# Start-up of the input projections: splitting the first weight unit among the transposed-input splits, and starting its matmuls chunk by chunk

A Trainium2 kernel in raw Bass, reviewed for correctness before it was run.

## The reference

~~~python
import jax
import jax.numpy as jnp
from jax import lax
import numpy as np
D_MODEL = 1024
BATCH = 1
SEQ = 512
DEPTH = 1
RET_HEADS = 4
RET_DK = 256
RET_DV = 512
RET_QK = RET_HEADS * RET_DK
RET_V = RET_HEADS * RET_DV
RET_CHUNK = 128
ROPE_BASE = 10000.0
LRU_WIDTH = 1536
LRU_BLOCKS = 8
LRU_BLOCK = LRU_WIDTH // LRU_BLOCKS
CONV_WIDTH = 4
LRU_C = 8.0
N_GROUPS = 4
EXPERTS_PER_GROUP = 8
N_EXPERTS = N_GROUPS * EXPERTS_PER_GROUP
TOP_K = 2
D_EXPERT = 512
MOE_ROWS = 128
IN_WIDTHS = (RET_QK, RET_QK, RET_V, RET_V, LRU_WIDTH, LRU_WIDTH, 2 * D_MODEL)
LN_EPS = 1e-5
DEEPNORM_ALPHA = (2.0 * DEPTH) ** 0.25
DEEPNORM_BETA = (8.0 * DEPTH) ** -0.25
kernel_name = 'hybrid_retention_rglru_hmoe_deepnorm'
def _layer_norm(x, g, b):
    xf = x.astype(jnp.float32)
    mu = xf.mean(-1, keepdims=True)
    var = jnp.square(xf - mu).mean(-1, keepdims=True)
    return ((xf - mu) * lax.rsqrt(var + LN_EPS) * g + b).astype(x.dtype)
def _head_norm(t):
    mu = t.mean(-1, keepdims=True)
    var = jnp.square(t - mu).mean(-1, keepdims=True)
    return (t - mu) * lax.rsqrt(var + LN_EPS)
def _rotary(t):
    S = t.shape[1]
    half = t.shape[-1] // 2
    inv = ROPE_BASE ** (-jnp.arange(half, dtype=jnp.float32) / half)
    ang = jnp.arange(S, dtype=jnp.float32)[:, None] * inv[None, :]
    cos = jnp.cos(ang)[None, :, None, :]
    sin = jnp.sin(ang)[None, :, None, :]
    t1, t2 = t[..., :half], t[..., half:]
    return jnp.concatenate([t1 * cos - t2 * sin, t1 * sin + t2 * cos], axis=-1)
def _retention(q, k, v):
    B, S, H, DK = q.shape
    DV = v.shape[-1]
    C = RET_CHUNK
    NC = S // C
    log_g = jnp.log1p(-(2.0 ** (-5.0 - jnp.arange(H, dtype=jnp.float32))))
    pos = jnp.arange(C, dtype=jnp.float32)
    diff = pos[:, None] - pos[None, :]
    causal = diff >= 0
    d_mask = jnp.where(causal[None], jnp.exp(log_g[:, None, None] * jnp.where(causal, diff, 0.0)[None]), 0.0)
    xi = jnp.exp(log_g[:, None] * (pos + 1.0)[None])
    zeta = jnp.exp(log_g[:, None] * (C - 1.0 - pos)[None])
    chunk_decay = jnp.exp(log_g * C)
    k = k * (DK ** -0.5)
    def to_chunks(t):
        return t.reshape(B, NC, C, H, t.shape[-1]).transpose(1, 0, 3, 2, 4)
    qc, kc, vc = to_chunks(q), to_chunks(k), to_chunks(v)
    def step(state, inp):
        qi, ki, vi = inp
        scores = jnp.einsum('bhnd,bhmd->bhnm', qi, ki) * d_mask
        inner = jnp.einsum('bhnm,bhme->bhne', scores, vi)
        cross = jnp.einsum('bhnd,bhde->bhne', qi, state) * xi[None, :, :, None]
        new_state = state * chunk_decay[None, :, None, None] + jnp.einsum(
            'bhmd,bhme->bhde', ki * zeta[None, :, :, None], vi)
        return new_state, inner + cross
    state0 = jnp.zeros((B, H, DK, DV), jnp.float32)
    _, out = lax.scan(step, state0, (qc, kc, vc))
    return out.transpose(1, 0, 3, 2, 4).reshape(B, S, H, DV)
def _causal_conv(u, w, b):
    out = lax.conv_general_dilated(
        u, w[:, None, :].astype(u.dtype), window_strides=(1,), padding=[(CONV_WIDTH - 1, 0)],
        dimension_numbers=('NWC', 'WIO', 'NWC'), feature_group_count=u.shape[-1])
    return out + b
def _rg_lru(u, w_r, b_r, w_i, b_i, lam):
    B, S, W = u.shape
    ub = u.reshape(B, S, LRU_BLOCKS, LRU_BLOCK)
    r = jax.nn.sigmoid(jnp.einsum('bsnc,ncd->bsnd', ub, w_r).reshape(B, S, W) + b_r)
    i = jax.nn.sigmoid(jnp.einsum('bsnc,ncd->bsnd', ub, w_i).reshape(B, S, W) + b_i)
    log_a = -LRU_C * r * jax.nn.softplus(-lam.astype(jnp.float32))
    a = jnp.exp(log_a)
    inp = jnp.sqrt(-jnp.expm1(2.0 * log_a)) * (i * u)
    def combine(left, right):
        a1, b1 = left
        a2, b2 = right
        return a1 * a2, a2 * b1 + b2
    _, h = lax.associative_scan(combine, (a, inp), axis=1)
    return h
def _hier_moe(x, w_group, b_group, w_exp_router, b_exp_router, w_e_gate, w_e_up, w_e_down):
    B, S, D = x.shape
    N = B * S
    xt = x.reshape(N, D)
    rows = jnp.arange(N)
    g_logits = (xt @ w_group + b_group).astype(jnp.float32)
    g_prob = jax.nn.softmax(g_logits, axis=-1)
    g_idx = jnp.argmax(g_logits, axis=-1)
    g_w = g_prob[rows, g_idx]
    e_logits = (xt @ w_exp_router + b_exp_router).astype(jnp.float32)
    e_logits = e_logits.reshape(N, N_GROUPS, EXPERTS_PER_GROUP)[rows, g_idx]
    top_v, top_i = lax.top_k(e_logits, TOP_K)
    weights = g_w[:, None] * jax.nn.softmax(top_v, axis=-1)
    expert = g_idx[:, None] * EXPERTS_PER_GROUP + top_i
    M = N * TOP_K
    flat_e = expert.reshape(M)
    flat_w = weights.reshape(M)
    flat_tok = jnp.repeat(rows, TOP_K)
    order = jnp.argsort(flat_e)
    se = flat_e[order]
    counts = jnp.zeros((N_EXPERTS,), jnp.int32).at[flat_e].add(1)
    padded = (counts + MOE_ROWS - 1) // MOE_ROWS * MOE_ROWS
    starts = jnp.cumsum(counts) - counts
    pad_ends = jnp.cumsum(padded)
    pad_starts = pad_ends - padded
    dest = pad_starts[se] + jnp.arange(M) - starts[se]
    n_groups_rows = -(-(M + N_EXPERTS * (MOE_ROWS - 1)) // MOE_ROWS)
    m_pad = n_groups_rows * MOE_ROWS
    row_tok = jnp.full((m_pad,), N, jnp.int32).at[dest].set(flat_tok[order])
    row_w = jnp.zeros((m_pad,), jnp.float32).at[dest].set(flat_w[order])
    group_e = jnp.minimum(
        jnp.searchsorted(pad_ends, jnp.arange(n_groups_rows) * MOE_ROWS, side='right'), N_EXPERTS - 1)
    x_rows = jnp.concatenate([xt, jnp.zeros((1, D), xt.dtype)], axis=0)[row_tok]
    x_rows = x_rows.reshape(n_groups_rows, MOE_ROWS, D)
    def expert_rows(args):
        xb, e = args
        h = jax.nn.silu(xb @ w_e_gate[e]) * (xb @ w_e_up[e])
        return h @ w_e_down[e]
    y_rows = lax.map(expert_rows, (x_rows, group_e)).reshape(m_pad, D)
    y = jax.ops.segment_sum(y_rows * row_w[:, None].astype(y_rows.dtype), row_tok, num_segments=N + 1)[:N]
    return y.reshape(B, S, D)
def _layer(x, w_in, b_merge, conv_w, conv_b, w_rg_r, b_rg_r, w_rg_i, b_rg_i, lru_lambda,
           w_ret_o, w_lru_o, w_out, ln1_g, ln1_b, w_group, b_group, w_exp_router, b_exp_router,
           w_e_gate, w_e_up, w_e_down, ln2_g, ln2_b):
    B, S, D = x.shape
    f32 = jnp.float32
    splits = [int(s) for s in np.cumsum(IN_WIDTHS)[:-1]]
    q, k, v, g, u_lru, gate_lru, gate_logits = jnp.split(x @ w_in, splits, axis=-1)
    q = _rotary(q.astype(f32).reshape(B, S, RET_HEADS, RET_DK))
    k = _rotary(k.astype(f32).reshape(B, S, RET_HEADS, RET_DK))
    v = v.astype(f32).reshape(B, S, RET_HEADS, RET_DV)
    ret = _head_norm(_retention(q, k, v)).reshape(B, S, RET_V)
    ret = (jax.nn.silu(g.astype(f32)) * ret).astype(x.dtype)
    u = _causal_conv(u_lru, conv_w, conv_b)
    h = _rg_lru(u.astype(f32), w_rg_r, b_rg_r, w_rg_i, b_rg_i, lru_lambda)
    lru = (jax.nn.gelu(gate_lru.astype(f32)) * h).astype(x.dtype)
    gates = jax.nn.sigmoid((gate_logits + b_merge).astype(f32)).astype(x.dtype)
    gate_ret, gate_rec = jnp.split(gates, 2, axis=-1)
    merged = gate_ret * (ret @ w_ret_o) + gate_rec * (lru @ w_lru_o)
    x = _layer_norm(DEEPNORM_ALPHA * x + merged @ w_out, ln1_g, ln1_b)
    moe = _hier_moe(x, w_group, b_group, w_exp_router, b_exp_router, w_e_gate, w_e_up, w_e_down)
    return _layer_norm(DEEPNORM_ALPHA * x + moe, ln2_g, ln2_b)
def setup_inputs(seed: int = 0) -> dict:
    key = jax.random.key(seed)
    ks = jax.random.split(key, 32)
    f32 = jnp.float32
    D = D_MODEL
    L = DEPTH
    sd = D ** -0.5
    beta = DEEPNORM_BETA
    def nrm(k, shape, scale):
        return jax.random.normal(k, shape, f32) * scale
    x = nrm(ks[0], (BATCH, SEQ, D), 1.0)
    w_in = jnp.concatenate([
        nrm(ks[1], (L, D, RET_QK), sd),
        nrm(ks[2], (L, D, RET_QK), sd),
        nrm(ks[3], (L, D, RET_V), sd * beta),
        nrm(ks[4], (L, D, RET_V), sd),
        nrm(ks[5], (L, D, LRU_WIDTH), sd),
        nrm(ks[6], (L, D, LRU_WIDTH), sd),
        nrm(ks[7], (L, D, 2 * D), sd)], axis=-1)
    b_merge = nrm(ks[8], (L, 2 * D), 0.01)
    conv_w = nrm(ks[9], (L, CONV_WIDTH, LRU_WIDTH), CONV_WIDTH ** -0.5)
    conv_b = nrm(ks[10], (L, LRU_WIDTH), 0.01)
    w_rg_r = nrm(ks[11], (L, LRU_BLOCKS, LRU_BLOCK, LRU_BLOCK), LRU_BLOCK ** -0.5)
    b_rg_r = nrm(ks[12], (L, LRU_WIDTH), 0.01)
    w_rg_i = nrm(ks[13], (L, LRU_BLOCKS, LRU_BLOCK, LRU_BLOCK), LRU_BLOCK ** -0.5)
    b_rg_i = nrm(ks[14], (L, LRU_WIDTH), 0.01)
    a_c = jax.random.uniform(ks[15], (L, LRU_WIDTH), f32, 0.9, 0.999)
    a0 = a_c ** (1.0 / LRU_C)
    lru_lambda = jnp.log(a0) - jnp.log1p(-a0)
    w_ret_o = nrm(ks[16], (L, RET_V, D), beta * RET_V ** -0.5)
    w_lru_o = nrm(ks[17], (L, LRU_WIDTH, D), beta * LRU_WIDTH ** -0.5)
    w_out = nrm(ks[18], (L, D, D), beta * sd)
    ln1_g = 1.0 + nrm(ks[19], (L, D), 0.01)
    ln1_b = nrm(ks[20], (L, D), 0.01)
    w_group = nrm(ks[21], (L, D, N_GROUPS), sd)
    b_group = nrm(ks[22], (L, N_GROUPS), 0.01)
    w_exp_router = nrm(ks[23], (L, D, N_EXPERTS), sd)
    b_exp_router = nrm(ks[24], (L, N_EXPERTS), 0.01)
    w_e_gate = nrm(ks[25], (L, N_EXPERTS, D, D_EXPERT), sd)
    w_e_up = nrm(ks[26], (L, N_EXPERTS, D, D_EXPERT), beta * sd)
    w_e_down = nrm(ks[27], (L, N_EXPERTS, D_EXPERT, D), beta * D_EXPERT ** -0.5)
    ln2_g = 1.0 + nrm(ks[28], (L, D), 0.01)
    ln2_b = nrm(ks[29], (L, D), 0.01)
    return {'x': x, 'w_in': w_in, 'b_merge': b_merge, 'conv_w': conv_w, 'conv_b': conv_b,
            'w_rg_r': w_rg_r, 'b_rg_r': b_rg_r, 'w_rg_i': w_rg_i, 'b_rg_i': b_rg_i,
            'lru_lambda': lru_lambda, 'w_ret_o': w_ret_o, 'w_lru_o': w_lru_o, 'w_out': w_out,
            'ln1_g': ln1_g, 'ln1_b': ln1_b, 'w_group': w_group, 'b_group': b_group,
            'w_exp_router': w_exp_router, 'b_exp_router': b_exp_router, 'w_e_gate': w_e_gate,
            'w_e_up': w_e_up, 'w_e_down': w_e_down, 'ln2_g': ln2_g, 'ln2_b': ln2_b}
def reference(x, w_in, b_merge, conv_w, conv_b, w_rg_r, b_rg_r, w_rg_i, b_rg_i, lru_lambda,
              w_ret_o, w_lru_o, w_out, ln1_g, ln1_b, w_group, b_group, w_exp_router, b_exp_router,
              w_e_gate, w_e_up, w_e_down, ln2_g, ln2_b):
    for l in range(DEPTH):
        x = _layer(x, w_in[l], b_merge[l], conv_w[l], conv_b[l], w_rg_r[l], b_rg_r[l], w_rg_i[l],
                   b_rg_i[l], lru_lambda[l], w_ret_o[l], w_lru_o[l], w_out[l], ln1_g[l], ln1_b[l],
                   w_group[l], b_group[l], w_exp_router[l], b_exp_router[l], w_e_gate[l], w_e_up[l],
                   w_e_down[l], ln2_g[l], ln2_b[l])
    return x
_drawn_inputs = setup_inputs
def setup_inputs(seed=0):
    import zlib
    import numpy as np
    out = dict(_drawn_inputs(seed))
    spreads = {}
    factors = {'b_merge': 8.0,
     'conv_b': 8.0,
     'w_rg_r': 3.251,
     'b_rg_r': 58.734,
     'b_rg_i': 29.144,
     'ln1_g': 4.825,
     'ln1_b': 5.105,
     'b_group': 8.0,
     'b_exp_router': 8.0,
     'ln2_g': 30.074,
     'ln2_b': 32.138}
    for name, (base, spread) in spreads.items():
        noise = np.random.default_rng([zlib.crc32(name.encode()), seed]).standard_normal(out[name].shape)
        drawn = base * np.exp(spread * noise) if base else spread * noise
        out[name] = jnp.asarray(drawn.astype(out[name].dtype))
    for name, factor in factors.items():
        out[name] = (out[name] * factor).astype(out[name].dtype)
    return out
~~~

## The kernel before

This version passed the check below.

Parts that the change does not touch are left out, as marked.

~~~python
from contextlib import ExitStack
import numpy as np
import concourse.bass as bass
from concourse import mybir
F32 = mybir.dt.float32
F32R = mybir.dt.float32r
BF16 = mybir.dt.bfloat16
I32 = mybir.dt.int32
ALU = mybir.AluOpType
ACT = mybir.ActivationFunctionType
AX = mybir.AxisListType.X
ds = bass.ds
P = 128
TOKENS, D = 512, 1024
TT = TOKENS // P
KD = D // P
HEADS, DK, DV = 4, 256, 512
WIDTH, BLOCK = 1536, 192
WT = WIDTH // P
GROUPS, PER_GROUP, EXPERTS, FE = 4, 8, 32, 512
OFF_Q, OFF_K, OFF_V = 0, HEADS * DK, 2 * HEADS * DK
OFF_G = OFF_V + HEADS * DV
OFF_U = OFF_G + HEADS * DV
OFF_GATE = OFF_U + WIDTH
OFF_MERGE = OFF_GATE + WIDTH
EPS = 1e-5
ALPHA = 2.0 ** 0.25
ROWS = 64
BLOCKS = TOKENS // ROWS
MAX_OVERFLOW = (2 * TOKENS) // ROWS - 1
LIST_COLS = BLOCKS * EXPERTS
OVER = (BLOCKS - 1) * EXPERTS
NO_ROW = 4096
V_CONV_W, V_CONV_B, V_BR, V_BI, V_LAM, V_MERGE, V_ROWS = 0, 48, 60, 72, 84, 96, 112
RING = 4
U_LRU = 0
U_GREC = U_LRU + 24
U_LO = U_GREC + 8
U_QK0 = U_LO + 16
U_HEAD = U_QK0 + 4
U_LAST = U_HEAD + 48
U_GRET = U_LAST + 8
U_RET3 = U_GRET + 8
U_OUT = U_RET3 + 4
U_END = U_OUT + 8
MRING, MSPLIT = 12, 3
PAIRS = (EXPERTS - 1) // 2
M_LAST = 4 + 6 * (EXPERTS - 1)
M_END = M_LAST + 2
# ... lines 50 to 73 left out
def layer(nc, io, out):
    ctx = ExitStack()
    with ctx:
        BASE = 16896
        ctx.enter_context(nc.sbuf_tensor("fence", [P, 53000], F32))
        def at(name, kb, shape, dt=F32):
            return nc.alloc_sbuf_tensor_at(name, shape, dt, offset=BASE + int(kb * 1024))
        def sem(name):
            return ctx.enter_context(nc.semaphore(name))
        bank = ctx.enter_context(nc.psum_tensor("bank", [P, 8, 512], F32))
# ... lines 84 to 168 left out
        x2_dram = nc.dram_tensor("x2_dram", [TOKENS, D], F32).ap()
        y_dram = nc.dram_tensor("y_dram", [2 * TOKENS, D], F32).ap()
        list_dram = nc.dram_tensor("list_dram", [ROWS * LIST_COLS, 1], I32).ap()
# ... lines 172 to 214 left out
        def _(sp):
            def load(u, dst_cols, src, k):
                sp.wait_ge(split_done, u.n + 1)
                dst = raw[:, u.slot, 0:dst_cols].rearrange("p (k n) -> p k n", k=k)
                sp.dma_start(dst, src).then_inc(loaded[u.slot], 16)
            def load_cols(u, col):
                load(u, 1024, w_in[:, :, ds(col, P)] if not isinstance(col, int) else w_in[:, :, col:col + P], KD)
# ... lines 222 to 284 left out
            for k in range(KD):
                u = Unit(U_OUT, k)
                sp.wait_ge(split_done, u.n + 1)
                sp.dma_start(raw[:, u.slot, :], w_out[k]).then_inc(loaded[u.slot], 16)
            sp.wait_ge(split_done, U_END + RING)
            sp.wait_ge(units_done, U_OUT + RING)
            sp.dma_start(ln1[:, 0, :], row(io["ln1_g"])).then_inc(ln1_in, 16)
            sp.dma_start(ln1[:, 1, :], row(io["ln1_b"])).then_inc(ln1_in, 16)
            sp.dma_start(x_res[:, :, :], io["x"][0].rearrange("(t p) d -> p t d", p=P)).then_inc(res_in, 16)
            sp.wait_ge(mrg_split, KD)
            def load_m(u, src):
                sp.wait_ge(m_split_ok, u.n + 1)
                k = 4 if src.shape[-1] == FE else 2
                sp.dma_start(m_raw[u.slot][:, :].rearrange("p (k n) -> p k n", k=k), src).then_inc(m_loaded[u.slot], 16)
            def expert(w, e, k0, k1):
                return w[:, ds(e, 1), k0:k1, :].rearrange("p e k n -> p (e k) n")
# ... lines 301 to 357 left out
        def _(pool):
# ... lines 359 to 389 left out
            def gather(col):
# ... lines 391 to 393 left out
                pool.indirect_dma_start(xg[0:ROWS, :], None, x2_dram, bass.IndirectOffsetOnAxis(ap=x_idx[0:ROWS, :], axis=0),
                                        bounds_check=last_x, oob_is_err=False).then_inc(xg_in, 16)
            def scatter(col):
                steps(pool.tensor_copy(y_idx[0:ROWS, :], lists[0:ROWS, ds(col, 1)] if not isinstance(col, int) else lists[0:ROWS, col:col + 1]))
                steps.wait()
                pool.sem_inc(marks, 1)
                pool.indirect_dma_start(y_dram, bass.IndirectOffsetOnAxis(ap=y_idx[0:ROWS, :], axis=0), y_sb[0:ROWS, :], None,
                                        bounds_check=last_y, oob_is_err=False).then_inc(y_sent, 16)
            def send(s, col):
                pool.wait_ge(y_ok, s + 2)
# ... lines 404 to 435 left out
            pool.wait_ge(ovf_ready, 1)
            n_over = pool.value_load(ovf_row[0:1, 32:33], min_val=0, max_val=MAX_OVERFLOW)
            with pool.If(n_over > 0):
                with pool.Fori(0, (MAX_OVERFLOW + 1) // 2) as i:
                    steps.enter(i, 4)
                    for b in range(2):
                        j = 2 * i + b
                        with pool.If(n_over > j):
                            col = pool.value_load(ovf_row[0:1, ds(j, 1)], min_val=0, max_val=LIST_COLS - 1)
                            pool.wait_ge(xe_turned, j + (EXPERTS + 1))
                            pool.wait_ge(xg_in, 16 * j + 16 * (EXPERTS + 2))
                            pool.sem_inc(marks, 1)
                            gather(col)
                            send(j + EXPERTS, col)
                            free_y(j + EXPERTS)
                    steps.leave((MAX_OVERFLOW + 1) // 2)
            pool.sem_inc(moe_done, 1)
            pool.wait_ge(x2a_ok, TT)
            for t in range(1, TT):
                pool.wait_ge(first_scaled, t)
                pool.tensor_tensor(x2[:, t, :], x2[:, t, :], y_rows[:, t, 0:D], ALU.add).then_inc(first_ok, 1)
        @block.scalar
        def _(act):
            def copy(dst, src):
                return act.activation(dst, src, ACT.Copy)
            def split_hi(u):
                act.wait_ge(loaded[u.slot], 16 * u.fill)
                act.wait_ge(units_done, u.n + 1)
                copy(w_hi[:, u.slot, :], raw[:, u.slot, :]).then_inc(hi_done, 1)
            def done(u):
                act.wait_ge(units_done, u.n + 1 + RING)
            act.sem_inc(tanh_ok, 3)
            act.sem_inc(sqrt_ok, 3)
            act.sem_inc(decay_ok, 3)
            for t in range(TT):
                act.dma_start(x_rows[:, t, :], x_view[t]).then_inc(x_in[t], 16)
            for k in range(KD):
                act.wait_ge(xt_turned, k + 1)
                copy(xt_hi[:, k, :], bank[:, k, :]).then_inc(xt_hi_ok, 1)
            for j in range(3):
                split_hi(Unit(U_LRU, j))
            act.wait_ge(lam_e, 1)
            act.activation(cur[:, 12:24], cur[:, 0:12], ACT.Exp, scale=-1.0).then_inc(lam_e, 1)
            def tail_gates(s, b):
                for j in range(3):
                    act.wait_ge(rg_done, 6 * s + 2 * j + 1 + 6)
                    act.activation(r_t[:, j, :], bank[:, j, :], ACT.Sigmoid, bias=cur_v[:, b, 5, j:j + 1]).then_inc(gates_ok, 1)
                    act.wait_ge(rg_done, 6 * s + 2 * j + 2 + 6)
                    act.activation(i_t[:, j, :], bank[:, (6, 7, 3)[j], :], ACT.Sigmoid, bias=cur_v[:, b, 6, j:j + 1]).then_inc(gates_ok, 1)
            def tail_decay(s, b):
                act.wait_ge(lru_split, 3 * s + 3)
                for j in range(3):
                    act.wait_ge(gates_ok, 6 * s + 2 * j + 1 + 6)
                    act.activation(s_t[:, j, :], r_t[:, j, :], ACT.Tanh, scale=cur_rate[:, 6 * b + j:6 * b + j + 1]).then_inc(tanh_ok, 1)
                for j in range(3):
                    act.wait_ge(tanh_ok, 3 * s + j + 1 + 3)
                    act.activation(r_t[:, j, :], r_t[:, j, :], ACT.Exp, scale=cur_rate[:, 6 * b + 3 + j:6 * b + 4 + j]).then_inc(decay_ok, 1)
                for j in range(3):
                    act.activation(s_t[:, j, :], s_t[:, j, :], ACT.Sqrt).then_inc(sqrt_ok, 1)
            def evict_u(s, b, j, u):
                done(u)
                act.wait_ge(tail_ok, 3 * s + j + 1)
                act.wait_ge(cur_ok, s + 1)
                copy(u_ext[:, j, 3:3 + TOKENS], bank[:, j, :])
                act.activation(conv[:, j, :], bank[:, j, :], ACT.Identity, bias=cur_v[:, b, 4, j:j + 1],
                               scale=cur_v[:, b, 3, j:j + 1]).then_inc(u_out, 1)
            with act.Fori(0, 2) as i:
                for half in range(2):
                    s = 2 * i + half
                    u = [Unit(U_LRU, 6 * half + j, i, 12) for j in range(6)]
                    split_hi(u[0].ahead(3))
                    if half:
                        tail_gates(s - 1, 0)
                        tail_decay(s - 1, 0)
                    else:
                        with act.If(i > 0):
                            tail_gates(s - 1, 1)
                            tail_decay(s - 1, 1)
                    split_hi(u[1].ahead(3))
                    split_hi(u[2].ahead(3))
                    evict_u(s, half, 0, u[0])
                    split_hi(u[3].ahead(3))
                    evict_u(s, half, 1, u[1])
                    evict_u(s, half, 2, u[2])
# ... lines 520 to 522 left out
                    for j in range(3):
                        act.wait_ge(conv_ok, 3 * s + j + 1)
                        copy(conv_hi[:, j, :], conv[:, j, :]).then_inc(conv_hi_ok, 1)
                    split_hi(u[4].ahead(3))
                    for j in range(3):
                        if j == 2:
                            split_hi(u[5].ahead(3))
                        done(u[3 + j])
                        act.activation(gelu[:, j, :], bank[:, 3 + j, :], ACT.Gelu_apprx_tanh).then_inc(gelu_ok, 1)
# ... lines 532 to 535 left out
            for k in range(KD):
                split_hi(Unit(U_GREC, k).ahead(3))
                if k == 0:
                    tail_gates(3, 1)
# ... lines 540 to 544 left out
            with act.Fori(0, 4) as i:
                for j in range(4):
                    split_hi(Unit(U_LO, j, i, 4).ahead(3))
            def hi_qk(h, a, b):
                for x in range(a, b):
# ... lines 550 to 557 left out
            def act_qk(h, u, ret=None):
                for j in range(4):
                    split_hi(u.ahead(j + 3))
                    if j == 2:
                        hi_qk(h, 0, 2)
# ... lines 563 to 565 left out
            def act_vg(h, u):
                for j in range(4):
                    split_hi(u.ahead(j + 3))
                done(u.ahead(3))
                act.wait_ge(pv_ok, 4 * h + 4)
# ... lines 571 to 579 left out
                for j in range(4):
                    split_hi(u.ahead(4 + j + 3))
                    done(u.ahead(4 + j))
                    act.activation(gated[:, j, :], bank[:, 4 + j, :], ACT.Silu).then_inc(silu_ok, 1)
# ... lines 584 to 590 left out
            with act.Fori(0, HEADS - 1) as h:
                act_vg(h, Unit(U_HEAD, 0, h, 16))
                act_qk(h + 1, Unit(U_HEAD, 8, h, 16), h)
                for j in range(4):
                    split_hi(Unit(U_HEAD, 12 + j, h, 16).ahead(3))
            act_vg(HEADS - 1, Unit(U_LAST))
            for k in range(KD):
                u = Unit(U_GRET, k)
                split_hi(u.ahead(3))
                done(u)
                act.wait_ge(p_split, 4 * HEADS)
# ... lines 602 to 604 left out
            def split_out_hi(n):
                if n < U_OUT:
                    return split_hi(Unit(n))
                u = Unit(n)
                act.wait_ge(loaded[u.slot], 16 * u.fill)
                act.wait_ge(units_done, U_RET3 + RING)
                copy(wo_hi[:, n - U_OUT, :], raw[:, u.slot, :]).then_inc(hi_done, 1)
            nxt = U_RET3 + 3
            for j in range(4):
# ... lines 614 to 640 left out
            def m_hi_part(u):
                act.wait_ge(m_loaded[u.slot], 16 * u.fill)
                act.wait_ge(m_done, u.n + 1)
                copy(m_hi[:, u.slot % MSPLIT, :], m_raw[u.slot][:, :]).then_inc(m_hi_ok, 1)
            def m_finished(u):
                act.wait_ge(m_done, u.n + 1 + MSPLIT)
# ... lines 647 to 701 left out
                            silu_part(j + EXPERTS, u.ahead(1))
                            ht_hi_part(j + EXPERTS)
                            m_hi_part(u.ahead(4))
                            m_hi_part(u.ahead(5))
                            y_out(j + EXPERTS, u.ahead(5))
            def scale_first(t):
                act.wait_ge(rows_in[t], 16)
                act.activation(y_rows[:, t, 0:D], y_rows[:, t, 0:D], ACT.Identity, scale=wts[:, 2 * t:2 * t + 1]).then_inc(first_scaled, 1)
            scale_first(1)
            for t in range(TT):
                if 1 <= t < TT - 1:
                    scale_first(t + 1)
                act.wait_ge(f_var, t + 1)
                act.activation(scale_v[:, 0:1], mv[:, 1:2], ACT.Sqrt).then_inc(f_std, 1)
        @block.vector
        def _(dve):
            step = Steps(dve, dve_steps)
            def tt(dst, a, b, op):
                return dve.tensor_tensor(dst, a, b, op)
            def sub(dst, a, b_r):
                return dve.tensor_tensor(dst, a, b_r.bitcast(F32), ALU.subtract)
            def split_lo(u):
                dve.wait_ge(hi_done, u.n + 1)
                sub(w_lo[:, u.slot, :], raw[:, u.slot, :], w_hi[:, u.slot, :]).then_inc(split_done, 1)
            def done(u):
                dve.wait_ge(units_done, u.n + 1 + RING)
            dve.sem_inc(split_done, RING)
            dve.sem_inc(rg_split, 1)
            dve.sem_inc(tail_ok, 3)
            dve.sem_inc(lru_split, 3)
            dve.sem_inc(lo_ok, 2)
            dve.sem_inc(ret_split, 4)
            dve.sem_inc(ret_out, 8)
            dve.sem_inc(m_split_ok, MRING)
            dve.wait_ge(vec_turned, 1)
            dve.tensor_copy(vec[:, :], bank[:, 7, 0:V_ROWS]).then_inc(vec_ready, 1)
            for k in range(KD):
                dve.wait_ge(xt_hi_ok, k + 1)
                sub(xt_lo[:, k, :], bank[:, k, :], xt_hi[:, k, :]).then_inc(xt_split, 1)
            step(dve.memset(u_ext[:, :, 0:3], 0.0))
            step.wait()
            for j in range(3):
                split_lo(Unit(U_LRU, j))
            dve.wait_ge(vec_ready, 1)
            lam, mag, e, s, s2, q = vec[:, V_LAM:V_LAM + 12], cur[:, 0:12], cur[:, 12:24], cur[:, 24:36], inv[:, 0:12], inv[:, 12:24]
            neg = inv[:, 24:36]
            step(dve.tensor_scalar(neg, lam, -1.0, None, ALU.mult))
            step.wait()
            tt(mag, lam, neg, ALU.max).then_inc(lam_e, 1)
            dve.wait_ge(lam_e, 2)
            step(dve.tensor_scalar(q, e, 2.0, None, ALU.add))
            step.wait()
            step(dve.reciprocal(s, q))
            step.wait()
            step(tt(s, s, e, ALU.mult))
            step.wait()
            step(tt(s2, s, s, ALU.mult))
            step.wait()
            step(dve.tensor_scalar(q, s2, 1.0 / 19, None, ALU.mult))
            for k in range(8, 0, -1):
                step.wait()
                step(dve.scalar_tensor_tensor(q, q, 1.0 / (2 * k + 1), s2, ALU.add, ALU.mult))
            step.wait()
            step(dve.scalar_tensor_tensor(q, q, 1.0, s, ALU.add, ALU.mult))
            step(dve.tensor_scalar(neg, neg, 0.0, 4.0, ALU.max, ALU.mult))
            step.wait()
            dve.scalar_tensor_tensor(rate[:, :], q, 8.0, neg, ALU.mult, ALU.add).then_inc(rate_ok, 1)
            dve.wait_ge(rate_ok, 1)
            def tail(s, j):
                r, iv, sq = r_t[:, j, :], i_t[:, j, :], s_t[:, j, :]
                dve.wait_ge(gates_ok, 6 * s + 2 * j + 2 + 6)
                step(tt(iv, iv, conv[:, j, :], ALU.mult))
                dve.wait_ge(sqrt_ok, 3 * s + j + 1 + 3)
                dve.wait_ge(decay_ok, 3 * s + j + 1 + 3)
                step(dve.scalar_tensor_tensor(sq, r, 1.0, sq, ALU.add, ALU.mult))
                step.wait()
                step(tt(iv, iv, sq, ALU.mult))
                step.wait()
                step(dve.tensor_tensor_scan(sq, r, iv, 0.0, ALU.mult, ALU.add))
                step.wait()
                dve.wait_ge(gelu_ok, 3 * s + j + 1 + 3)
# ... lines 783 to 808 left out
            def lru_slots(i, half):
                s = 2 * i + half
                u = [Unit(U_LRU, 6 * half + j, i, 12) for j in range(6)]
                split_lo(u[0].ahead(3))
                block_vectors(s, half)
                for j in range(3):
                    if half:
                        tail(s - 1, j)
                    else:
# ... lines 818 to 820 left out
                        with dve.Else():
                            dve.sem_inc(dve_steps, step.done - before)
                    split_lo(u[1 + j].ahead(3))
                    if j == 1:
                        dve.wait_ge(cur_ok, s + 1)
# ... lines 826 to 830 left out
                for j in range(3):
                    dve.wait_ge(conv_hi_ok, 3 * s + j + 1)
                    sub(conv_lo[:, j, :], conv[:, j, :], conv_hi[:, j, :]).then_inc(conv_split, 1)
                split_lo(u[4].ahead(3))
                split_lo(u[5].ahead(3))
                if half:
                    lru_parts(s - 1)
# ... lines 838 to 849 left out
            for k in range(KD):
                split_lo(Unit(U_GREC, k).ahead(3))
                if 1 <= k <= 3:
                    tail(3, k - 1)
# ... lines 854 to 856 left out
            with dve.Fori(0, 4) as i:
                for cc in range(2):
                    for j in range(2):
                        split_lo(Unit(U_LO, 2 * cc + j, i, 4).ahead(3))
                    done(Unit(U_LO, 2 * cc + 1, i, 4))
                    m = merge[:, ds(2 * i + cc, 1), :].rearrange("p a n -> p (a n)")
                    tt(m, m, bank[:, cc, :], ALU.mult).then_inc(lo_ok, 1)
            def rotate(h, a):
                cos, sin = rope[:, 0, :], rope[:, 1, :]
                for x, (f, g, op) in enumerate(((cos, sin, ALU.subtract), (sin, cos, ALU.add))):
                    if not (isinstance(h, int) and h == 0 and a + x == 0):
                        dve.wait_ge(roped, 4 * h + a + x)
                    step(tt(rope_a[:, :], bank[:, a, :], f, ALU.mult))
# ... lines 870 to 958 left out
            def split_out_lo(n):
                u = Unit(n)
                dve.wait_ge(hi_done, n + 1)
                if n < U_OUT:
                    sub(w_lo[:, u.slot, :], raw[:, u.slot, :], w_hi[:, u.slot, :]).then_inc(split_done, 1)
                else:
                    sub(wo_lo[:, n - U_OUT, :], raw[:, u.slot, :], wo_hi[:, n - U_OUT, :]).then_inc(split_done, 1)
            nxt = U_RET3 + 3
            dve.wait_ge(gret_ok, KD)
# ... lines 968 to 1068 left out
            exp_row = over_c[:, 0:32]
            slot = af[:, 0:8].rearrange("p (t k) -> p t k", k=2)
            eidx = af[:, 8:16].rearrange("p (t k) -> p t k", k=2)
            for k, mem in enumerate((mem0, mem1)):
# ... lines 1073 to 1075 left out
                step.wait()
                step(dve.tensor_reduce(slot[:, :, k], m3, AX, ALU.add))
                step(dve.tensor_reduce(eidx[:, :, k], me3, AX, ALU.add))
                step.wait()
# ... lines 1080 to 1111 left out
            def m_lo_part(u):
                dve.wait_ge(m_hi_ok, u.n + 1)
                sub(m_lo[:, u.slot % MSPLIT, :], m_raw[u.slot][:, :], m_hi[:, u.slot % MSPLIT, :]).then_inc(m_split_ok, 1)
            def xe_lo_part(s):
                dve.wait_ge(xe_hi_ok, s + 1)
# ... lines 1117 to 1143 left out
                    dve_next(2 * i + b, Unit(4 + 6 * b, 0, i, 12, MRING))
            dve_next(EXPERTS - 2, Unit(4 + 12 * PAIRS, ring=MRING))
            ht_lo_part(EXPERTS - 1)
            n_over = dve.value_load(ovf_row[0:1, 32:33], min_val=0, max_val=MAX_OVERFLOW)
            with dve.If(n_over > 0):
                with dve.Fori(0, (MAX_OVERFLOW + 1) // 2) as i:
                    for b in range(2):
                        j = 2 * i + b
                        with dve.If(n_over > j):
                            u = Unit(M_END + 6 * b, 0, i, 12, MRING)
                            xe_lo_part(j + (EXPERTS + 1))
                            for k in range(4):
                                m_lo_part(u.ahead(k))
                            h_part(j + EXPERTS, u.ahead(3))
                            ht_lo_part(j + EXPERTS)
                            m_lo_part(u.ahead(4))
                            m_lo_part(u.ahead(5))
            dve.wait_ge(x2a_ok, TT)
            dve.wait_ge(ln2_in, 32)
            for t in range(TT):
                dve.wait_ge(rows_in[t], 16)
                if t:
                    dve.wait_ge(first_ok, t)
                for k in ((0, 1) if t == 0 else (1,)):
                    step(dve.scalar_tensor_tensor(x2[:, t, :], y_rows[:, t, D * k:D * k + D], wts[:, 2 * t + k:2 * t + k + 1],
                                                  x2[:, t, :], ALU.mult, ALU.add))
                    step.wait()
                layer_norm(t, ln2, f_var, f_std, f_ok)
        @block.tensor
        def _(pe):
            def products(dst, pairs, first=True, last=True):
                n = len(pairs)
                for x, (sh, sl, mh, ml) in enumerate(pairs):
                    pe.matmul(dst, sh, mh, start=first and x == 0, stop=False)
                    pe.matmul(dst, sh, ml, start=False, stop=False)
                    ins = pe.matmul(dst, sl, mh, start=False, stop=last and x == n - 1)
                return ins
            def ready(u):
                pe.wait_ge(split_done, u.n + 1 + RING)
            def cols_unit(u, b):
                ready(u)
                products(bank[:, b, :], [(w_hi[:, u.slot, P * k:P * k + P], w_lo[:, u.slot, P * k:P * k + P],
                                          xt_hi[:, k, :], xt_lo[:, k, :]) for k in range(KD)]).then_inc(units_done, 1)
            pe.sem_inc(units_done, RING)
            pe.sem_inc(rg_done, 6)
            pe.sem_inc(scored, 4)
            pe.sem_inc(pv_ok, 4)
            pe.sem_inc(turned, 4)
            pe.sem_inc(m_done, MSPLIT)
            pe.sem_inc(gates_ok, 6)
            pe.sem_inc(gelu_ok, 3)
            pe.sem_inc(normed_ok, 4)
            pe.sem_inc(y_ok, 1)
            pe.wait_ge(ident_ok, 2)
            pe.wait_ge(vec_in, 96)
            pe.transpose(bank[:, 7, 0:V_ROWS], vec_rows[0:V_ROWS, :], ident[0:V_ROWS, 0:V_ROWS]).then_inc(vec_turned, 1)
            for k in range(KD):
                for t in range(TT):
                    if k == 0:
                        pe.wait_ge(x_in[t], 16)
                    if k == 7 and t == 0:
                        pe.wait_ge(vec_ready, 1)
                    last = pe.transpose(bank[:, k, P * t:P * t + P], x_rows[:, t, P * k:P * k + P], ident[:, :])
                last.then_inc(xt_turned, 1)
            pe.wait_ge(xt_split, KD)
            def rg_tiles(s):
                pe.wait_ge(rg_split, s + 2)
                pe.wait_ge(conv_split, 3 * s + 3)
                where = {(0, 0): 0, (1, 0): 128, (0, 1): 256, (1, 1): 384, (2, 1): 512, (1, 2): 640, (2, 2): 768}
                for o, ins_t in enumerate(((0, 1), (0, 1, 2), (1, 2))):
                    for g, b in ((0, o), (1, (6, 7, 3)[o])):
                        if g == 0:
                            pe.wait_ge(u_out, 3 * s + o + 1)
                        elif o == 2:
                            pe.wait_ge(gelu_ok, 3 * s + 1 + 3)
                        pairs = [(rg_hi[:, g, where[o, t]:where[o, t] + P], rg_lo[:, g, where[o, t]:where[o, t] + P],
                                  conv_hi[:, t, :], conv_lo[:, t, :]) for t in ins_t]
                        products(bank[:, b, :], pairs).then_inc(rg_done, 1)
            with pe.Fori(0, 2) as i:
                for half in range(2):
                    s = 2 * i + half
                    for j in range(3):
                        pe.wait_ge(gates_ok, 6 * s + 2 * j + 1)
                        cols_unit(Unit(U_LRU, 6 * half + j, i, 12), j)
                    for j in range(3):
                        pe.wait_ge(gelu_ok, 3 * s + j + 1)
                        if j == 0:
                            pe.wait_ge(gates_ok, 6 * s + 6)
                        cols_unit(Unit(U_LRU, 6 * half + 3 + j, i, 12), 3 + j)
                    rg_tiles(s)
            for k in range(KD):
                if k < 2:
                    pe.wait_ge(gelu_ok, 12 + 3)
                else:
                    pe.wait_ge(grec_ok, k - 1)
                cols_unit(Unit(U_GREC, k), 4 + k % 2)
            pe.wait_ge(lru_split, WT + 3)
            pe.wait_ge(gates_ok, 24 + 6)
            with pe.Fori(0, 4) as i:
                for cc in range(2):
                    pe.wait_ge(lo_ok, 2 * i + cc + 1)
                    for j in range(2):
                        u = Unit(U_LO, 2 * cc + j, i, 4)
                        ready(u)
                        products(bank[:, cc, :], [(w_hi[:, u.slot, P * k:P * k + P], w_lo[:, u.slot, P * k:P * k + P],
                                                   lru_hi[:, 6 * j + k, :], lru_lo[:, 6 * j + k, :]) for k in range(6)],
                                 j == 0, j == 1).then_inc(units_done, 1)
            pe.wait_ge(lo_ok, 8 + 2)
            pe.wait_ge(grec_ok, KD)
            def pe_qk(h, u, ret=None):
                for j in range(4):
                    if j == 3 and ret is not None:
                        turn(ret)
                    pe.wait_ge(normed_ok, 4 * h + j + 1)
                    cols_unit(u.ahead(j), j)
            def turn(h):
                pe.wait_ge(normed_ok, 4 * h + 8)
                for j in range(4):
                    pe.wait_ge(silu_ok, 4 * h + j + 1)
                    for t in range(TT):
                        last = pe.transpose(bank[:, 4 + j, P * t:P * t + P], normed[:, t, P * j:P * j + P], ident[:, :])
                    last.then_inc(turned, 1)
            def pe_vg(h, u):
                for m in range(4):
                    ready(u.ahead(m))
                    slot = u.ahead(m).slot
                    for t in range(TT):
                        if m == 0:
                            pe.wait_ge(ret_out, 8 * h + 4 + t + 1)
                        last = products(bank[:, 4 + t, :], [
                            (xt_hi[:, 2 * m + k, P * t:P * t + P], xt_lo[:, 2 * m + k, P * t:P * t + P],
                             w_hi[:, slot, DV * k:DV * k + DV], w_lo[:, slot, DV * k:DV * k + DV]) for k in range(2)], m == 0, m == 3)
                    last.then_inc(units_done, 1)
                pe.wait_ge(qk_split, 4 * h + 4)
                for c_ in range(TT):
                    q0 = P * c_
                    products(bank[:, c_, 0:TOKENS - q0], [(qk_hi[:, 2 + k, q0:q0 + P], qk_lo[:, 2 + k, q0:q0 + P],
                                                          qk_hi[:, k, q0:TOKENS], qk_lo[:, k, q0:TOKENS]) for k in range(2)]).then_inc(scored, 1)
                for j in range(4):
                    pe.wait_ge(v_split, 4 * h + j + 1)
                    cols_unit(u.ahead(4 + j), 4 + j)
                spans = [0, 512, 896, 1152]
                for t in range(TT):
                    pe.wait_ge(p_split, 4 * h + t + 1)
                    products(bank[:, t, :], [(p_hi[:, spans[k] + P * (t - k):spans[k] + P * (t - k) + P],
                                              p_lo[:, spans[k] + P * (t - k):spans[k] + P * (t - k) + P],
                                              v_hi[:, k, :], v_lo[:, k, :]) for k in range(t + 1)]).then_inc(pv_ok, 1)
            def pe_ret(h, u):
                pe.wait_ge(ret_split, 4 * h + 8)
                for j in range(4):
                    ready(u.ahead(j))
                    slot = u.ahead(j).slot
                    for k in (2 * j, 2 * j + 1):
                        if k >= 4:
                            pe.wait_ge(ret_out, 8 * h + k - 3 + 8)
                        last = products(bank[:, 4 + k % 4, :], [
                            (w_hi[:, slot, 256 * x + P * (k % 2):256 * x + P * (k % 2) + P],
                             w_lo[:, slot, 256 * x + P * (k % 2):256 * x + P * (k % 2) + P],
                             ret_hi[:, x, :], ret_lo[:, x, :]) for x in range(4)])
                    last.then_inc(units_done, 1)
            pe_qk(0, Unit(U_QK0))
            with pe.Fori(0, HEADS - 1) as h:
# ... lines 1306 to 1309 left out
            for k in range(KD):
# ... lines 1311 to 1313 left out
                if k >= 4:
                    pe.wait_ge(gret_ok, k - 3)
                cols_unit(Unit(U_GRET, k), k % 4)
            pe_ret(HEADS - 1, Unit(U_RET3))
            def turn_x2(t):
# ... lines 1319 to 1321 left out
                for k in range(KD):
                    last = pe.transpose(bank[:, 4 + k // 4, P * (k % 4):P * (k % 4) + P], x2[:, t, P * k:P * k + P], ident[:, :])
                last.then_inc(x2_turned, 1)
            def router(t):
                pe.wait_ge(x2t_ok, t + 1)
                pe.wait_ge(router_in, 64)
                for k in range(KD):
                    last = pe.matmul(bank[:, 6, 36 * t:36 * t + 36], x2_t[:, t % 2, P * k:P * k + P], w_rt[:, 36 * k:36 * k + 36],
                                     start=k == 0, stop=k == KD - 1)
                last.then_inc(routed, 1)
            pe.wait_ge(split_done, U_END + RING)
            pe.wait_ge(gret_ok, KD)
            for t in range(TT):
                if t >= 2:
                    pe.wait_ge(z_ok, 2 * t - 2)
                for k in range(KD):
                    if t == 0:
                        pe.wait_ge(mrg_split, k + 1)
                    for half in range(2):
                        last = products(bank[:, 2 * (t % 2) + half, :], [
                            (mrg_hi[:, k, P * t:P * t + P], mrg_lo[:, k, P * t:P * t + P],
                             wo_hi[:, k, 512 * half:512 * half + 512], wo_lo[:, k, 512 * half:512 * half + 512])], k == 0, k == KD - 1)
                last.then_inc(proj_ok, 1)
                if t:
                    if t == 1:
# ... lines 1347 to 1354 left out
            for t in range(TT + 1):
                dst = bank[:, 7, 32 * t:32 * t + 32]
                for k in range(min(t + 1, TT)):
                    last = pe.matmul(dst, tri_bf[:, :] if k == t else ones_bf[:, :], mem_bf[:, 32 * k:32 * k + 32],
                                     start=k == 0, stop=k == min(t, TT - 1))
            last.then_inc(ranked, 1)
            pe.wait_ge(ovf_ok, 1)
            pe.transpose(bank[0:1, 7, 256:256 + P], ovf_col[:, :], ident[:, :]).then_inc(ovf_turned, 1)
            def turn_x(s, ahead=0):
                pe.wait_ge(xg_in, 16 * s + 16 * (1 + ahead))
                if not (isinstance(s, int) and s == 0):
                    pe.wait_ge(xe_split, s)
                pe.sem_inc(marks, 1)
                for k in range(KD):
                    last = pe.transpose(bank_x[:, k, 0:ROWS], xg[0:ROWS, P * k:P * k + P], ident[0:ROWS, 0:ROWS])
                last.then_inc(xe_turned, 1)
            def gate_up(s, u):
                pe.wait_ge(xe_split, s + 1)
# ... lines 1373 to 1380 left out
            def turn_h(s):
                pe.wait_ge(h_ok, s + 1)
                pe.sem_inc(marks, 1)
                for k in range(4):
                    last = pe.transpose(bank_h[:, k, 0:ROWS], h_sb[0:ROWS, P * k:P * k + P], ident[0:ROWS, 0:ROWS])
                last.then_inc(h_turned, 1)
            def down(s, u):
                pe.wait_ge(ht_split, s + 1)
                pe.wait_ge(y_ok, s + 1)
                for half in range(2):
# ... lines 1391 to 1393 left out
                    for b in range(2):
                        last = products(bank[:, 2 + b, :], [
                            (ht_hi[:, 2 * half + k, :], ht_lo[:, 2 * half + k, :],
                             m_hi[:, sl, 1024 * k + 512 * b:1024 * k + 512 * b + 512], m_lo[:, sl, 1024 * k + 512 * b:1024 * k + 512 * b + 512])
                            for k in range(2)], half == 0, half == 1)
                    last.then_inc(m_done, 1)
            turn_x(0)
            gate_up(0, Unit(0, ring=MRING))
# ... lines 1402 to 1425 left out
_INS = ['x', 'w_in', 'b_merge', 'conv_w', 'conv_b', 'w_rg_r', 'b_rg_r', 'w_rg_i', 'b_rg_i', 'lru_lambda', 'w_ret_o',
# ... lines 1427 to 1437 left out
def kernel(**inputs):
# ... lines 1439 to 1445 left out
    for name, value in given.items():
        a = np.ascontiguousarray(value)
        arrays[f"in_{name}_dram"] = a
        io[name] = nc.dram_tensor(f"in_{name}_dram", a.shape, mybir.dt.from_np(a.dtype), kind="ExternalInput").ap()
    out = nc.dram_tensor("out_0_dram", (1, TOKENS, D), F32, kind="ExternalOutput").ap()
# ... lines 1451 to 1454 left out
~~~

## The change

The first LRU projection used to wait until all eight chunks of the transposed input had been split into high and low parts, and its weight unit was split only after that. Now the scalar and vector engines split weight unit 0 right after input chunk 3. The tensor engine starts unit 0 as soon as its weights are ready, waiting for each input chunk just before multiplying by it. This hides weight splitting and the tail of the input split behind matmuls without changing their order.

~~~diff
--- before.py
+++ after.py
@@ -471,9 +471,11 @@
                 act.dma_start(x_rows[:, t, :], x_view[t]).then_inc(x_in[t], 16)
             for k in range(KD):
                 act.wait_ge(xt_turned, k + 1)
                 copy(xt_hi[:, k, :], bank[:, k, :]).then_inc(xt_hi_ok, 1)
-            for j in range(3):
+                if k == 3:
+                    split_hi(Unit(U_LRU))
+            for j in (1, 2):
                 split_hi(Unit(U_LRU, j))
             act.wait_ge(lam_e, 1)
             act.activation(cur[:, 12:24], cur[:, 0:12], ACT.Exp, scale=-1.0).then_inc(lam_e, 1)
             def tail_gates(s, b):
@@ -737,11 +739,13 @@
             dve.tensor_copy(vec[:, :], bank[:, 7, 0:V_ROWS]).then_inc(vec_ready, 1)
             for k in range(KD):
                 dve.wait_ge(xt_hi_ok, k + 1)
                 sub(xt_lo[:, k, :], bank[:, k, :], xt_hi[:, k, :]).then_inc(xt_split, 1)
+                if k == 3:
+                    split_lo(Unit(U_LRU))
             step(dve.memset(u_ext[:, :, 0:3], 0.0))
             step.wait()
-            for j in range(3):
+            for j in (1, 2):
                 split_lo(Unit(U_LRU, j))
             dve.wait_ge(vec_ready, 1)
             lam, mag, e, s, s2, q = vec[:, V_LAM:V_LAM + 12], cur[:, 0:12], cur[:, 12:24], cur[:, 24:36], inv[:, 0:12], inv[:, 12:24]
             neg = inv[:, 24:36]
@@ -1179,12 +1183,16 @@
                     ins = pe.matmul(dst, sl, mh, start=False, stop=last and x == n - 1)
                 return ins
             def ready(u):
                 pe.wait_ge(split_done, u.n + 1 + RING)
-            def cols_unit(u, b):
+            def cols_unit(u, b, splitting=False):
                 ready(u)
-                products(bank[:, b, :], [(w_hi[:, u.slot, P * k:P * k + P], w_lo[:, u.slot, P * k:P * k + P],
-                                          xt_hi[:, k, :], xt_lo[:, k, :]) for k in range(KD)]).then_inc(units_done, 1)
+                for k in range(KD):
+                    if splitting:
+                        pe.wait_ge(xt_split, k + 1)
+                    last = products(bank[:, b, :], [(w_hi[:, u.slot, P * k:P * k + P], w_lo[:, u.slot, P * k:P * k + P],
+                                                     xt_hi[:, k, :], xt_lo[:, k, :])], k == 0, k == KD - 1)
+                last.then_inc(units_done, 1)
             pe.sem_inc(units_done, RING)
             pe.sem_inc(rg_done, 6)
             pe.sem_inc(scored, 4)
             pe.sem_inc(pv_ok, 4)
@@ -1204,9 +1212,9 @@
                     if k == 7 and t == 0:
                         pe.wait_ge(vec_ready, 1)
                     last = pe.transpose(bank[:, k, P * t:P * t + P], x_rows[:, t, P * k:P * k + P], ident[:, :])
                 last.then_inc(xt_turned, 1)
-            pe.wait_ge(xt_split, KD)
+            pe.wait_ge(xt_split, 3)
             def rg_tiles(s):
                 pe.wait_ge(rg_split, s + 2)
                 pe.wait_ge(conv_split, 3 * s + 3)
                 where = {(0, 0): 0, (1, 0): 128, (0, 1): 256, (1, 1): 384, (2, 1): 512, (1, 2): 640, (2, 2): 768}
@@ -1223,9 +1231,9 @@
                 for half in range(2):
                     s = 2 * i + half
                     for j in range(3):
                         pe.wait_ge(gates_ok, 6 * s + 2 * j + 1)
-                        cols_unit(Unit(U_LRU, 6 * half + j, i, 12), j)
+                        cols_unit(Unit(U_LRU, 6 * half + j, i, 12), j, half == 0 and j == 0)
                     for j in range(3):
                         pe.wait_ge(gelu_ok, 3 * s + j + 1)
                         if j == 0:
                             pe.wait_ge(gates_ok, 6 * s + 6)
~~~

## The check

The check is the build for the chip, then a run in the instruction-level simulator with its race detector on. The run must end, and the outputs must be finite and agree with the reference within bounds. The ways it can end:

A. it passes
B. a data race: two accesses to the same memory (SBUF, PSUM or DRAM) that nothing orders, a PSUM bank conflict among them
C. a semaphore race: a wait that different increments can meet, or an increment or clear that is not ordered with a wait and can change what the wait sees
D. deadlock or hang: instructions wait on each other for ever, whether the build finds the cycle, the simulator stops, or the run times out
E. NaN or inf turns up in an output or on the way
F. wrong values: finite, but they differ from the reference by more than the check allows
G. a read of memory that was never written or still holds another tile's data, or an access out of bounds
H. the build refuses the kernel: no space, an operand or instruction that the hardware rules do not allow, or a check of the builder such as low-precision accumulation
I. the chip stops the program with an error

## The review, before the run

**PSUM banks at the start.** The transposes fill banks 0 to 7. ACT copies bank `k` to `xt_hi`, and DVE subtracts from it to make `xt_lo`. Unit 0 then writes bank 0.
- The reads of bank 0 are ordered by ACT `xt_hi_ok`, then DVE `xt_split`, then `pe.wait_ge(xt_split, 3)`.
- `ready(u)` for unit 0 waits for `split_done` 0+1+4 = 5. DVE reaches 5 only after its `k == 3` subtraction, so `xt_split` is already at least 4.
- While unit 0 runs, ACT and DVE may still read banks 4 to 7. PE writes only bank 0, and its own transposes precede it in program order, so no bank is shared.
- Units 1 and 2 write banks 1 and 2 after unit 0, whose last chunk waits for `xt_split` 8. Banks 3 to 7 are reused later still.

**Input operands.** Chunk `k` of `xt_hi` and `xt_lo` is read after `pe.wait_ge(xt_split, k + 1)`. Only DVE increments `xt_split`, once per chunk and in order. DVE waited for `xt_hi_ok`, so ACT's write is covered too.
- In trip `i = 1` the same eight waits are met at once, because the count stays at 8.
- `splitting` is false for every other unit, and all of them follow unit 0 on PE.

**Weight ring.** Unit 0's `split_hi` needs `loaded[0]` and `units_done` at least 1. PE adds `RING` = 4 to `units_done` at the top of its stream.
- `split_lo` waits for `hi_done` 1. ACT still emits units 0, 1, 2 in order, then unit 3 in the loop, and DVE does the same, so `u.n + 1` stays exact. The loops `for j in (1, 2)` do not repeat unit 0.
- SP reloads raw slot 0 for unit 4 at `split_done` 5, after both readers of raw slot 0. That can happen earlier than before and is still ordered.
- ACT writes `w_hi` slot 0 for unit 4 only at `units_done` 5, after unit 0 finished.

**Deadlock.** ACT at `k == 3` waits for a weight load that SP may issue once DVE's initial `sem_inc(split_done, RING)` is in. DVE waits for ACT. PE's transposes 4 to 7 wait for neither, except bank 7 on `vec_ready`, which DVE posted before its split loop. PE's later waits for chunks 4 to 7 are fed by ACT and DVE, which need only those transposes. There is no cycle in the visible code. A hidden SP wait on later chunks before loading unit 0 would make one, but the shown `load` has only the `split_done` wait.

**Accumulation.** `products` now gets one pair per call, with `k == 0` and `k == KD - 1` as `first` and `last`. `start` is set only on the first matmul and `stop` only on the last. The 24 products run in the old order, and nothing else touches bank 0 while the group is open. The final instruction increments `units_done` once. Numerics are unchanged.

**Least trusted place.** Buffers are placed by hand with `at(...)`, and the map is not shown. `w_hi` and `w_lo` slot 0 were formerly written after all transposes had read `x_rows`. Now they can be written while PE still transposes chunks 4 to 7. An overlay of `x_rows` on either buffer would become a race.

Such an overlay looks unlikely. The weight ring is live from the start, while the LRU buffers are free until later. The `u_ext` memset still follows the complete chunk loop, so an overlay there stays ordered. The weakened meaning of `split_done` 5, which no longer implies all transposes, matters only if a hidden DMA relied on it; the visible `load` touches only `raw`.

**Build.** `Unit(U_LRU)` uses defaults already used by `Unit(U_LAST)`. The new waits use Python constants and no new operand shape appears.

Chances: A 86%, B 7%, C 1%, D 3%, E 0.5%, F 1%, G 0.5%, H 0.5%, I 0.5%.

Forecast: A

## The result

The version passed the check.

## Which parts matter

Each of these was run through the same check:

- the change without its part at lines 475 to 475 (from `for j in range(3):`) of the kernel before: passed the check
- the change without its part at lines 1208 to 1208 (from `pe.wait_ge(xt_split, KD)`) of the kernel before: passed the check

## Why

**Operands of unit 0.** The old `pe.wait_ge(xt_split, KD)` covered all eight chunks at once. Now each chunk is covered by `pe.wait_ge(xt_split, k + 1)`, issued just before the products that read `xt_hi[:, k, :]` and `xt_lo[:, k, :]`. DVE increments `xt_split` once per chunk, and only after `dve.wait_ge(xt_hi_ok, k + 1)`, so one count covers both ACT's write and DVE's. Waiting for `k` instead would let PE read a chunk whose low part is still being written (not run). In trip `i = 1` the count is already 8, so the same waits pass at once.

**Bank 0.** Unit 0 writes the bank that chunk 0 was read from. The wait for `xt_split` 1 already orders that write after both reads. `ready(u)` adds a second guard: it needs `split_done` 5, which DVE posts after its `k == 3` subtraction in program order. The rewritten `pe.wait_ge(xt_split, 3)` is therefore covered by other waits. With `KD` put back there, the kernel still passed, so the smaller value is not needed for correctness. Removing that line altogether was not run. ACT and DVE may still read banks 4 to 7, but PE is writing only bank 0. Units 1 and 2 follow the last chunk wait of unit 0.

**Accumulation.** Each call to `products` now has one pair, with `k == 0` and `k == KD - 1` passed as `first` and `last`. With the defaults `first=True, last=True` every chunk would restart the group, and bank 0 would end with chunk 7 alone: finite, wrong values (not run). The Trainium skill's page "PSUM — Partial Sum Buffer" states that such a start clears the written bits and overwrites. One `last.then_inc(units_done, 1)` remains per unit, so that count is unchanged.

**Split counts.** ACT and DVE each take units 0, 1, 2 in order, and `for j in (1, 2):` drops unit 0 from the later loop. Leaving `range(3)` beside the added `split_hi` on ACT would add one to `hi_done`, and DVE's wait for unit 1 could then be met by the second split of unit 0 (not run).

**No cycle.** ACT's chunk loop waits on `xt_turned` and, at `k == 3`, on unit 0's load and on `units_done` 1, which PE's initial increment meets; it does not wait on `xt_split`. PE's transposes need only `x_in`, the identity and the `vec` steps, which come earlier. In the run with ACT's part left out, DVE stops at `k == 3` for `hi_done` until ACT has copied all eight chunks and split unit 0. That passed; in the visible code, what ACT needs from DVE to get there (`vec_ready`, through PE's transposes into bank 7, and the initial `split_done` increment, through SP's load) is posted before DVE's chunk loop.

**What stays open.** The buffer map is left out, so the text alone does not exclude an overlay of `x_rows` on the weight ring. The pass shows no race there in this run. No run leaves out the per-chunk waits, and no timing is shown.

## On a chip

The pass gives no chip timing, so whether the earlier start saves time is open; nothing shown measures it. On PSUM collisions, the code keeps PE in bank 0 while ACT and DVE can still read banks 4 to 7, and the skill's "PSUM — Partial Sum Buffer" page reports that accesses to different banks run clean.

## The review in hindsight

The forecast was right. The deciding step was to replace the one removed guarantee with the waits that now stand in its place: `xt_split` at `k + 1` for each chunk, and `ready(u)` for the weights. The review then checked what `split_done` 5 no longer implies.

The deadlock argument also held: PE's transposes 4 to 7 do not depend on the early split. The run with ACT's part left out agrees, since DVE then waits longer at `k == 3` and the kernel still finishes.

The review lists `pe.wait_ge(xt_split, 3)` in the chain that protects bank 0; its next bullet, that `xt_split` is at least 4 once `split_done` is 5, already implies that this wait is redundant. The wait for chunk 0, before the first matmul, does that work too. The overlay of `x_rows` on the weight ring was judged unlikely by reasoning about lifetimes. The map that would settle it is left out, so keeping a share for B was fair.

## What to carry to other kernels

When one wait for a whole set becomes waits for each piece, list everything the old wait ordered: operands, the reuse of the destination bank, and later work that relied on it. Find the new wait for each.
When one long product chain becomes several calls, check that only the first call starts the group and that the completion count still rises once.
When one item is pulled out of a loop, check that the later loop skips it on each engine that counts it. Moving it early on DVE alone passed in the run with ACT's part left out; where two engines differ like this, check that the engine being waited for needs nothing, directly or through a third engine, that the waiting engine posts only after its wait.
